# A change to a kernel

A Trainium2 kernel in Tile. Each change is traced through the code before it is run; then its result is given, and at the end why.

## The inputs

From the reference program:

~~~python
D_MODEL = 1024
BATCH = 1
SEQ = 1024
DEPTH = 2
CHUNK = 64
D_MIX = D_MODEL
GROUP_W = D_MIX // 4
NORM_EPS = 1e-6
MASK_VALUE = -1e30
GATE_FLOOR = 1e-20
A_KERNEL = 31
B_HEADS = 4
B_DK = GROUP_W // B_HEADS
B_DV = GROUP_W // B_HEADS
C_HEADS = 4
C_HEADDIM = GROUP_W // C_HEADS
C_GROUPS = 2
C_STATE = 128
C_CONV = 4
C_XBC = GROUP_W + 2 * C_GROUPS * C_STATE
D_HEADS = 4
D_Q_RANK = 256
D_KV_RANK = 128
D_NOPE = 64
D_ROPE = 32
D_VDIM = GROUP_W // D_HEADS
ROPE_THETA = 10000.0
Q_BLOCK = 128
IN_SPLITS = (GROUP_W, GROUP_W, GROUP_W,
             GROUP_W, GROUP_W, GROUP_W, GROUP_W,
             C_XBC, C_HEADS, GROUP_W,
             D_Q_RANK, D_KV_RANK, D_ROPE, GROUP_W)
N_IN = sum(IN_SPLITS)
kernel_name = 'hymba_style_streaming_hybrid_trunk'
~~~

The reference program's inputs, by name, type and shape:

~~~text
x: float32 [1, 1024, 1024]
positions: int32 [1, 1024]
pre_norm_g: float32 [2, 1024]
post_norm_g: float32 [2, 1024]
w_in: float32 [2, 1024, 3492]
w_out: float32 [2, 1024, 1024]
a_dw_w: float32 [2, 31, 256]
a_dw_b: float32 [2, 256]
a_ln_g: float32 [2, 256]
a_ln_b: float32 [2, 256]
a_pw_w: float32 [2, 256, 256]
a_pw_b: float32 [2, 256]
b_lb_logits: float32 [2, 256]
b_norm_g: float32 [2, 256]
c_conv_w: float32 [2, 4, 768]
c_conv_b: float32 [2, 768]
c_dt_bias: float32 [2, 4]
c_a_log: float32 [2, 4]
c_d: float32 [2, 4]
c_norm_g: float32 [2, 256]
d_qa_g: float32 [2, 256]
d_qb_w: float32 [2, 256, 384]
d_kva_g: float32 [2, 128]
d_kvb_w: float32 [2, 128, 512]
~~~

## The kernel

This version passes the check below. Parts that the changes do not touch are left out, as marked.

~~~python
import math
from contextlib import ExitStack
import numpy as np
import concourse.bass as bass
import concourse.tile as tile
from concourse import mybir
from concourse._compat import with_exitstack
F32 = mybir.dt.float32
F32R = mybir.dt.float32r
BF16 = mybir.dt.bfloat16
I32 = mybir.dt.int32
U8 = mybir.dt.uint8
AF = mybir.ActivationFunctionType
ALU = mybir.AluOpType
AX = mybir.AxisListType
PSUM = bass.MemoryType.PSUM
DRAM = bass.MemoryType.DRAM
NBLK = 19
NK4 = 6
NT1, NT15, NT2 = 7, 3, 4
P = 128
S = 1024
D = 1024
NT = S // P
SMA = ("psg", "ptp", "pty", "pab", "pcb", "psV", "ptA")
KD = D // P
L = 2
ND = 416
NV = 260
EPS = 1e-6
ORDER = list(range(NT))[::-1]
LN_EPS = 1e-5
SCALE = 96.0 ** -0.5
PLAN = {
    "v": (0, 21, 8), "a": (21, 62, 41), "fq": (62, 105, 41), "dt": (70, 80, 9), "conv": (45, 320, 120),
    "gb": (105, 127, 21), "b": (108, 250, 132), "ga": (127, 168, 21), "gd": (168, 209, 21), "gc": (209, 250, 21),
    "x": (250, 311, 61.5), "at": (325, 390, 17), "c": (312, 393, 48.2), "d": (314, 398, 72),
    "att": (402, 510, 144.8), "w": (400, 500, 8),
}
C_DWW, C_DWB, C_LNG, C_LNB = 0, 62, 64, 66
C_CW, C_CB = 68, 92
C_BG, C_CG, C_QAG, C_KVG = 98, 100, 102, 104
C_LB = 105
NCOL = 109
R_PWB, R_DTB, R_ALOG, R_D = 0, 256, 260, 264
NROW = 268
@with_exitstack
def trunk_kernel(ctx, tc, x, pos, pre_g, post_g, wd, wv, w256, wo, cols, rows, pw, qb, kvb,
                 ident, tri, lmask, invf, negmask, halfrow, bones, out):
    nc = tc.nc
    V, A, T, G = nc.vector, nc.scalar, nc.tensor, nc.gpsimd
    cst = ctx.enter_context(tc.tile_pool(name="cst", bufs=1))
    lay = ctx.enter_context(tc.tile_pool(name="lay", bufs=1))
    wst = ctx.enter_context(tc.tile_pool(name="wst", bufs=2))
    dram = ctx.enter_context(tc.tile_pool(name="scr", bufs=1, space=DRAM))
    pbig = ctx.enter_context(tc.tile_pool(name="pbig", bufs=2, space=PSUM))
    psm = ctx.enter_context(tc.tile_pool(name="psm", bufs=2, space=PSUM))
    def big(name):
        return pbig.tile([P, 1024], F32, tag="big", name=name)
    def sm(name):
        tag = "smA" if name in SMA else "smB"
        return psm.tile([P, 512], F32, tag=tag, name=name)
    idn = cst.tile([P, P], F32, name="idn")
    nc.sync.dma_start(out=idn, in_=ident)
    trit = cst.tile([P, P], F32, name="trit")
    nc.gpsimd.dma_start(out=trit, in_=tri)
    msk = cst.tile([P, 576], U8, name="msk")
    nc.gpsimd.dma_start(out=msk, in_=lmask)
    negb = cst.tile([P, P], BF16, name="negb")
    nc.gpsimd.dma_start(out=negb, in_=negmask)
    halfb = cst.tile([1, 192], BF16, name="halfb")
    nc.gpsimd.dma_start(out=halfb, in_=halfrow)
    ones = cst.tile([P, P], F32, name="ones")
    G.memset(ones, 1.0)
    bon = cst.tile([P, 2], F32, name="bon")
    nc.gpsimd.dma_start(out=bon, in_=bones)
    eps = cst.tile([P, 2], F32, name="eps")
    G.memset(eps[:, 0:1], EPS)
    G.memset(eps[:, 1:2], LN_EPS)
    hpi = cst.tile([P, 1], F32, name="hpi")
    G.memset(hpi, math.pi / 2)
    def rstd(out_, ms, e=0):
        A.activation(out_, ms, AF.Ln, bias=eps[:, e:e + 1])
        A.activation(out_, out_, AF.Exp, scale=-0.5)
    cosT = cst.tile([P, NT, 2, 16], F32, name="cosT")
    sinT = cst.tile([P, NT, 2, 16], F32, name="sinT")
    with tc.tile_pool(name="rot", bufs=1) as rp:
        posi = rp.tile([P, NT], I32, name="posi")
        nc.sync.dma_start(out=posi, in_=pos)
        posf = rp.tile([P, NT], F32, name="posf")
        V.tensor_copy(posf, posi)
        inv = rp.tile([P, 16], F32, name="inv")
        nc.sync.dma_start(out=inv, in_=invf.partition_broadcast(P))
        ang = rp.tile([P, NT, 16], F32, name="ang")
        V.tensor_tensor(ang, posf.unsqueeze(2).to_broadcast([P, NT, 16]),
                        inv.unsqueeze(1).to_broadcast([P, NT, 16]), op=ALU.mult)
        nn = rp.tile([P, NT, 16], F32, name="nn")
        V.tensor_scalar(nn, ang, 1.0 / (2 * math.pi), 12582912.0, op0=ALU.mult, op1=ALU.add)
        V.tensor_scalar(nn, nn, -12582912.0, None, op0=ALU.add)
        c1 = 6.28125
        c2 = float(np.float32(np.float64(2 * math.pi - c1)).view(np.uint32) & np.uint32(0xFFFFF000)) if False else 0.0019350051879882812
        c3 = float(2 * math.pi - c1 - c2)
        for c in (c1, c2, c3):
            V.scalar_tensor_tensor(ang, nn, -c, ang, op0=ALU.mult, op1=ALU.add)
        V.tensor_scalar(ang, ang, 3.1415925, -3.1415925, op0=ALU.min, op1=ALU.max)
        A.activation(sinT[:, :, 1, :], ang, AF.Sin)
        V.scalar_tensor_tensor(ang, ang, -1.0, ang, op0=ALU.mult, op1=ALU.max)
        A.activation(cosT[:, :, 0, :], ang, AF.Sin, scale=-1.0, bias=hpi)
        V.tensor_copy(cosT[:, :, 1, :], cosT[:, :, 0, :])
        V.tensor_scalar(sinT[:, :, 0, :], sinT[:, :, 1, :], -1.0, None, op0=ALU.mult)
    ysp = dram.tile([S, D], F32, name="ysp")
    xsp = dram.tile([S, D], F32, name="xsp")
    gsp = dram.tile([S, D], F32, name="gsp")
    acsp = dram.tile([NT * 4, P], F32, name="acsp")
    def split(hi, lo, src):
        A.copy(hi, src)
        V.tensor_tensor(lo, src, hi.bitcast(F32), op=ALU.subtract)
    def load_chunk(l, which, idx=0, spare=None):
        hs, ls = [], []
        if which == "d":
            parts, kk, n = 4, 2, ND
        elif which == "v":
            parts, kk, n = 2, 4, NV
        else:
            parts, kk, n = 2, 4, 256
        for q in range(parts):
            src = wd[l, q] if which == "d" else wv[l, q] if which == "v" else w256[l, idx, q]
            raw = wst.tile([P, kk, n], F32, tag="raw", name="raw")
            nc.sync.dma_start(out=raw, in_=src)
            if spare is not None and q == parts - 1:
                h = spare.tile([P, kk, n], F32R, tag="k4", name="wh4", bufs=NK4)
                lo = spare.tile([P, kk, n], F32R, tag="k4", name="wl4", bufs=NK4)
            else:
                h = wst.tile([P, kk, n], F32R, tag="wh", name="wh", bufs=3)
                lo = wst.tile([P, kk, n], F32R, tag="wl", name="wl", bufs=3)
            split(h, lo, raw)
            for k in range(kk):
                hs.append(h[:, k, :])
                ls.append(lo[:, k, :])
        return hs, ls
    def proj_tok(hT, hs, ls, i, n, ps):
        hh, hl = hT
        for k in range(KD):
            a = hh[:, k, i * P:(i + 1) * P]
            b = hl[:, k, i * P:(i + 1) * P]
            T.matmul(ps[:, :n], a, hs[k], start=(k == 0), stop=False)
            T.matmul(ps[:, :n], a, ls[k], start=False, stop=False)
            T.matmul(ps[:, :n], b, hs[k], start=False, stop=(k == KD - 1))
    def proj_feat(hT, hs, ls, m, ps):
        hh, hl = hT
        for k in range(KD):
            w = hs[k][:, m * P:(m + 1) * P]
            wl = ls[k][:, m * P:(m + 1) * P]
            for h in range(2):
                T.matmul(ps[:, h * 512:(h + 1) * 512], w, hh[:, k, h * 512:(h + 1) * 512],
                         start=(k == 0), stop=False)
            for h in range(2):
                T.matmul(ps[:, h * 512:(h + 1) * 512], w, hl[:, k, h * 512:(h + 1) * 512],
                         start=False, stop=False)
            for h in range(2):
                T.matmul(ps[:, h * 512:(h + 1) * 512], wl, hh[:, k, h * 512:(h + 1) * 512],
                         start=False, stop=(k == KD - 1))
            yield 1.28
    def pre_norm(pool, xt, gpre, hT, i):
        hh, hl = hT
        hn = pool.tile([P, D], F32, tag="hn", name="hn", bufs=2)
        ss = pool.tile([P, 1], F32, tag="ss", name="ss", bufs=4)
        A.activation(hn, xt, AF.Square, scale=1.0 / 32, accum_out=ss)
        rstd(ss, ss)
        V.scalar_tensor_tensor(hn, xt, ss, gpre, op0=ALU.mult, op1=ALU.mult)
        for g in range(2):
            ps = sm("pst")
            for k in range(4):
                T.transpose(ps[:, k * P:(k + 1) * P], hn[:, (g * 4 + k) * P:(g * 4 + k + 1) * P], idn)
            split(hh[:, g * 4:g * 4 + 4, i * P:(i + 1) * P], hl[:, g * 4:g * 4 + 4, i * P:(i + 1) * P],
                  ps.rearrange("p (k t) -> p k t", k=4))
    class Thread:
        def __init__(self, gen, start, end, total):
            self.gen, self.start, self.span, self.total = gen, start, end - start, total
            self.done = 0.0
        def pos(self):
            return self.start + self.span * self.done / self.total
    def weave(threads, until):
        while threads:
            t = min(threads, key=Thread.pos)
            if t.pos() > until:
                return
            w = next(t.gen, None)
            if w is None:
                threads.remove(t)
            else:
                t.done += w
    sides = ["left", "right"]
    hpool = tc.alloc_tile_pool(name="h0", bufs=1, side="left")
    hT = (hpool.tile([P, KD, S], F32R, name="hh0"), hpool.tile([P, KD, S], F32R, name="hl0"))
    with tc.tile_pool(name="x0", bufs=4, side="right") as xp:
        gpre = xp.tile([P, D], F32, tag="gpre", name="gpre", bufs=1)
        nc.gpsimd.dma_start(out=gpre, in_=pre_g[0].partition_broadcast(P))
        for i in range(NT):
            xt = xp.tile([P, D], F32, tag="xt", name="xt")
            (nc.sync if i % 2 == 0 else nc.scalar).dma_start(out=xt, in_=x[i * P:(i + 1) * P, :])
            pre_norm(xp, xt, gpre, hT, i)
    for l in range(L):
        my, other = sides[l % 2], sides[1 - l % 2]
        col = lay.tile([P, NCOL], F32, tag="col", name="col")
        nc.gpsimd.dma_start(out=col, in_=cols[l])
        row = lay.tile([P, NROW], F32, tag="row", name="row")
        nc.gpsimd.dma_start(out=row, in_=rows[l].partition_broadcast(P))
        br = tc.alloc_tile_pool(name=f"br{l}", bufs=1, side=other)
        pwt = br.tile([P, 2, 256], F32, tag="pwt", name="pwt")
        qbt = br.tile([P, 2, 384], F32, tag="qbt", name="qbt")
        kvt = br.tile([P, 512], F32, tag="kvt", name="kvt")
        def shaped(t, shape):
            if shape is not None and len(shape) == 3:
                t = t.rearrange("p (a b) -> p a b", a=shape[1])
            elif shape is not None and len(shape) == 4:
                t = t.rearrange("p (a b c) -> p a b c", a=shape[1], b=shape[2])
            return t
        def blk(name, n=512, shape=None, parts=P):
            return shaped(br.tile([parts, n], F32, tag="blk", name=name, bufs=NBLK, padded_shape=[P, 544]), shape)
        def k4(name, shape=None):
            return shaped(br.tile([P, S], F32, tag="k4", name=name, bufs=NK4), shape)
        def tmp(n, name, shape=None, parts=P):
            tag, cap, nb = ("t1k", 256, NT1) if n <= 256 else ("t15", 384, NT15) if n <= 384 else ("t2k", 512, NT2)
            return shaped(br.tile([parts, n], F32, tag=tag, name=name, bufs=nb, padded_shape=[P, cap]), shape)
        def small(n, name, bufs=2, shape=None):
            return shaped(br.tile([P, n], F32, tag=name, name=name, bufs=bufs), shape)
        def rows4(dt_, c, g):
            return dt_[g * 512:(g + 1) * 512, c * 256:(c + 1) * 256].rearrange("(j p) n -> p j n", p=P)
        gates = {}
        def gate(idx, c, keep=False):
            hs, ls = load_chunk(l, "w", idx)
            for g in range(2):
                gt = k4("gt", (P, 4, 256)) if keep else None
                for j in range(4):
                    ps = sm("psg")
                    proj_tok(hT, hs, ls, g * 4 + j, 256, ps)
                    if not keep and j % 2 == 0:
                        gt = tmp(512, "gt", (P, 2, 256))
                    A.copy(gt[:, j if keep else j % 2, :], ps[:, :256])
                    if not keep and j % 2 == 1:
                        A.activation(gt, gt, AF.Silu)
                        nc.gpsimd.dma_start(out=rows4(gsp, c, g)[:, j - 1:j + 1, :], in_=gt)
                    yield 2.6
                if keep:
                    A.activation(gt, gt, AF.Silu)
                    gates[c, g] = gt
                yield 0.1
        def get_gate(c, g):
            if (c, g) in gates:
                return gates[c, g]
            gt = k4("gl", (P, 4, 256))
            nc.gpsimd.dma_start(out=gt, in_=rows4(gsp, c, g))
            return gt
        def put_y(c, g, gt):
            nc.gpsimd.dma_start(out=rows4(ysp, c, g), in_=gt)
        dtr = small(32, "dtr", 1, (P, NT, 4))
        vB = []
        def th_v():
            hs, ls = load_chunk(l, "v")
            for i in range(NT):
                if i % 2 == 0:
                    vt = blk("vB", 512, (P, 2, 256))
                ps = sm("psV")
                proj_tok(hT, hs, ls, i, NV, ps)
                A.copy(vt[:, i % 2, :], ps[:, :256])
                V.tensor_copy(dtr[:, i, :], ps[:, 256:260])
                vB.append(vt[:, i % 2, :])
                yield 1
        dt, da, nacs = small(32, "dt", 1, (P, NT, 4)), small(32, "da", 1, (P, NT, 4)), small(32, "nacs", 1)
        wdec, dcy, ecs = (small(32, n_, 1, (P, NT, 4)) for n_ in ("wdec", "dcy", "ecs"))
        def th_dt():
            def bc4(ap):
                return ap.unsqueeze(1).to_broadcast([P, NT, 4])
            dta, dtb = small(32, "dta", 1, (P, NT, 4)), small(32, "dtb", 1, (P, NT, 4))
            nega = small(4, "nega", 1)
            V.tensor_tensor(dtr, dtr, bc4(row[:, R_DTB:R_DTB + 4]), op=ALU.add)
            V.scalar_tensor_tensor(dta, dtr, -1.0, dtr, op0=ALU.mult, op1=ALU.max)
            A.activation(dta, dta, AF.Exp, scale=-1.0)
            A.activation(nega, row[:, R_ALOG:R_ALOG + 4], AF.Exp)
            V.tensor_scalar(nega, nega, -1.0, None, op0=ALU.mult)
            V.tensor_scalar(dtb, dta, 2.0, None, op0=ALU.add)
            V.reciprocal(dtb, dtb)
            V.tensor_tensor(dta, dta, dtb, op=ALU.mult)
            V.tensor_tensor(dtb, dta, dta, op=ALU.mult)
            V.tensor_scalar(dt, dtb, 1.0 / 17, 1.0 / 15, op0=ALU.mult, op1=ALU.add)
            yield 1
            for n in (13, 11, 9, 7, 5, 3, 1):
                V.tensor_tensor(dt, dt, dtb, op=ALU.mult)
                V.tensor_scalar(dt, dt, 1.0 / n, None, op0=ALU.add)
                yield 1
            V.scalar_tensor_tensor(dt, dt, 2.0, dta, op0=ALU.mult, op1=ALU.mult)
            V.scalar_tensor_tensor(dt, dtr, 0.0, dt, op0=ALU.max, op1=ALU.add)
            V.tensor_tensor(da, dt, bc4(nega), op=ALU.mult)
            pcs = sm("pcs")
            daf = da.rearrange("p t h -> p (t h)")
            T.matmul(pcs[:, 0:32], trit, daf, start=True, stop=True)
            T.matmul(pcs[:, 32:64], ones, daf, start=True, stop=True)
            V.tensor_scalar(nacs, pcs[:, 0:32], -1.0, None, op0=ALU.mult)
            V.tensor_tensor(wdec.rearrange("p t h -> p (t h)"), pcs[:, 32:64], nacs, op=ALU.add)
            A.activation(wdec, wdec, AF.Exp)
            A.activation(dcy.rearrange("p t h -> p (t h)"), pcs[:, 32:64], AF.Exp)
            A.activation(ecs.rearrange("p t h -> p (t h)"), pcs[:, 0:32], AF.Exp)
            acs = small(32, "acs", 1)
            V.tensor_copy(acs, pcs[:, 0:32])
            pct = sm("pct")
            T.transpose(pct[0:32, 0:P], acs, idn)
            acT = br.tile([32, P], F32, tag="acT", name="acT")
            V.tensor_copy(acT, pct[0:32, 0:P])
            nc.gpsimd.dma_start(out=acsp, in_=acT)
            yield 1
        hpads, ca = {}, {}
        def th_a():
            nc.gpsimd.dma_start(out=pwt, in_=pw[l])
            for m in range(2):
                hs, ls = load_chunk(l, "w", 2 + m)
                ps = big("psA")
                yield from proj_feat(hT, hs, ls, 0, ps)
                sg = k4("sg")
                A.activation(sg, ps, AF.Sigmoid)
                ps = big("psA")
                yield from proj_feat(hT, hs, ls, 1, ps)
                for h in range(2):
                    hp = blk("hpad", 542)
                    if h == 0:
                        G.memset(hp[:, 0:30], 0.0)
                        V.tensor_tensor(hp[:, 30:542], ps[:, 0:512], sg[:, 0:512], op=ALU.mult)
                    else:
                        V.tensor_tensor(hp, ps[:, 482:1024], sg[:, 482:1024], op=ALU.mult)
                    hpads[m, h] = hp
        def th_conv():
            for m in range(2):
                w = [col[:, C_DWW + m * 31 + k:C_DWW + m * 31 + k + 1] for k in range(31)]
                for h in range(2):
                    hp = hpads[m, h]
                    t = blk("ca")
                    A.activation(t, hp[:, 30:542], AF.Identity, scale=w[30], bias=col[:, C_DWB + m:C_DWB + m + 1])
                    for k in range(30):
                        V.scalar_tensor_tensor(t, hp[:, k:k + 512], w[k], t, op0=ALU.mult, op1=ALU.add)
                        yield 1
                    ca[m, h] = t
        def th_atail():
            for g in range(2):
                mv = small(8, "mvA", 2, (P, 4, 2))
                pts = []
                gt = get_gate(0, g)
                for j in range(4):
                    pt = sm("ptA")
                    for m in range(2):
                        T.transpose(pt[:, m * P:(m + 1) * P], ca[m, g][:, j * P:(j + 1) * P], idn)
                    st = small(6, "stA", 2)
                    V.bn_stats(st, pt[:, 0:256])
                    V.bn_aggr(mv[:, j, :], st)
                    hn = tmp(256, "hnA")
                    A.copy(hn, pt[:, 0:256])
                    pts.append(hn)
                    yield 1
                rstd(mv[:, :, 1], mv[:, :, 1], 1)
                yield 0.5
                for j in range(4):
                    hn = pts[j]
                    V.tensor_scalar(hn, hn, mv[:, j, 0:1], mv[:, j, 1:2], op0=ALU.subtract, op1=ALU.mult)
                    pt2 = sm("pt2A")
                    hs_ = tmp(256, "hsA", (P, 2, P))
                    for m in range(2):
                        T.transpose(pt2[:, m * P:(m + 1) * P], hn[:, m * P:(m + 1) * P], idn)
                        A.activation(hs_[:, m, :], pt2[:, m * P:(m + 1) * P], AF.Silu,
                                     scale=col[:, C_LNG + m:C_LNG + m + 1], bias=col[:, C_LNB + m:C_LNB + m + 1])
                    py = sm("pyA")[:, 0:256]
                    for m in range(2):
                        T.matmul(py, hs_[:, m, :], pwt[:, m, :], start=(m == 0), stop=(m == 1))
                    V.tensor_tensor(hn, py, row[:, R_PWB:R_PWB + 256], op=ALU.add)
                    V.tensor_tensor(gt[:, j, :], hn, gt[:, j, :], op=ALU.mult)
                    yield 1
                put_y(0, g, gt)
        qp, kr_, fg = {}, {}, {}
        def th_fq():
            lbt = small(6, "lbt", 1)
            if l > 0:
                lg = col[:, C_LB:C_LB + 4]
                V.tensor_tensor(lbt[:, 0:2], lg[:, 0:2], lg[:, 2:4], op=ALU.max)
                for d in range(2):
                    V.tensor_tensor(lbt[:, 2 + 2 * d:4 + 2 * d], lg[:, 2 * d:2 * d + 2], lbt[:, 0:2], op=ALU.subtract)
                A.activation(lbt[:, 2:6], lbt[:, 2:6], AF.Exp)
                V.tensor_tensor(lbt[:, 0:2], lbt[:, 2:4], lbt[:, 4:6], op=ALU.add)
                V.reciprocal(lbt[:, 0:2], lbt[:, 0:2])
                for d in range(2):
                    V.tensor_tensor(lbt[:, 2 + 2 * d:4 + 2 * d], lbt[:, 2 + 2 * d:4 + 2 * d], lbt[:, 0:2], op=ALU.mult)
                V.tensor_tensor(lbt[:, 0:2], lbt[:, 2:4], lbt[:, 4:6], op=ALU.add)
                V.tensor_tensor(lbt[:, 0:2], lbt[:, 0:2], lbt[:, 2:4], op=ALU.subtract)
                V.tensor_scalar(lbt[:, 2:4], lbt[:, 0:2], -1.0, 1.0, op0=ALU.mult, op1=ALU.add)
            for m in range(2):
                hs, ls = load_chunk(l, "w", m)
                ps = big("psF")
                yield from proj_feat(hT, hs, ls, 0, ps)
                for h in range(2):
                    hp_ = ps[:, h * 512:(h + 1) * 512]
                    f, k_ = blk("fg"), blk("krb")
                    A.activation(f, hp_, AF.Sigmoid)
                    A.activation(k_, hp_, AF.Sigmoid, scale=-1.0)
                    if l > 0:
                        lb, om = lbt[:, m:m + 1], lbt[:, 2 + m:3 + m]
                        V.tensor_scalar(f, f, om, lb, op0=ALU.mult, op1=ALU.add)
                        V.tensor_scalar(k_, k_, om, None, op0=ALU.mult)
                    V.tensor_scalar(f, f, 1e-20, None, op0=ALU.max)
                    fg[m, h], kr_[m, h] = f, k_
                ps = big("psQ")
                yield from proj_feat(hT, hs, ls, 1, ps)
                for h in range(2):
                    qp[m, h] = blk("qp")
                    A.copy(qp[m, h], ps[:, h * 512:(h + 1) * 512])
        def th_b():
# ... lines 413 to 418 left out
            for g in range(2):
# ... lines 420 to 440 left out
                for lev in range(7):
# ... lines 442 to 446 left out
                    for m in range(2):
# ... lines 448 to 462 left out
                        V.tensor_tensor(nx, pv[:, :, 0], pv[:, :, 1], op=ALU.mult)
                        nxt.append(nx)
                        yield 2
                    for c in range(2):
                        V.copy_predicated(
                            amat[c].rearrange("p a (b o u) -> p a b o u", o=2, u=u)[:, :, :, 1, :],
                            msk[:, lev * 64:(lev + 1) * 64].rearrange("p (b u) -> p b u", u=u).unsqueeze(1).to_broadcast([P, 8, nb, u]),
                            pl[:, c * 512:(c + 1) * 512].rearrange("p (a b u) -> p a b u", a=8, u=u))
                    yield 1
                    prev = nxt
                    toff += w // 2
                for m in range(2):
                    G.tensor_tensor(qp[m, g], qz[m][:, 0, :], qz[m][:, 1, :], op=ALU.add)
                gt = get_gate(1, g)
                ms = small(16, "msB", 2)
                for t_ in range(4):
                    i = g * 4 + t_
                    csl = slice(t_ * P, (t_ + 1) * P)
                    po = sm("poB")[:, 0:256]
                    for h in range(4):
                        m, r = h // 2, h % 2
                        T.matmul(po[:, h * 64:(h + 1) * 64], amat[t_ // 2][:, (t_ % 2) * 4 + m * 2 + r, :],
                                 vB[i][:, h * 64:(h + 1) * 64], start=(h == 0), stop=False, skip_group_check=True)
                    for m in range(2):
                        T.matmul(po[:, m * P:(m + 1) * P], qp[m, g][:, csl], stB[:, m, :],
                                 start=False, stop=(m == 1), skip_group_check=True)
                    if i < NT - 1:
                        ptk = sm("ptkB")
                        for m in range(2):
                            T.transpose(ptk[:, m * P:(m + 1) * P], kr_[m, g][:, csl], idn)
                        kt = tmp(256, "ktB")
                        A.copy(kt, ptk[:, 0:256])
                        pS = sm("pSB")
                        for h in range(4):
                            r0 = (h % 2) * 64
                            T.matmul(pS[r0:r0 + 64, (h // 2) * 64:(h // 2) * 64 + 64], kt[:, h * 64:(h + 1) * 64],
                                     vB[i][:, h * 64:(h + 1) * 64], start=True, stop=True)
                        for m in range(2):
                            for r in range(2):
                                rs, cs = slice(r * 64, r * 64 + 64), slice(r * 64, r * 64 + 64)
                                V.scalar_tensor_tensor(stB[rs, m, cs], stB[rs, m, cs], prev[m][rs, t_:t_ + 1],
                                                       pS[rs, m * 64:(m + 1) * 64], op0=ALU.mult, op1=ALU.add)
                    sq = tmp(256, "sqB", (P, 4, 64))
                    A.activation(sq, po.rearrange("p (h d) -> p h d", h=4), AF.Square, scale=1.0 / 8)
                    V.tensor_reduce(ms[:, t_ * 4:t_ * 4 + 4], sq, AX.X, ALU.add)
                    V.tensor_tensor(gt[:, t_, :], po, gt[:, t_, :], op=ALU.mult)
                    yield 5
                rstd(ms, ms)
                gv = gt.rearrange("p j (h d) -> p (j h) d", h=4)
                V.tensor_tensor(gv, gv, ms.unsqueeze(2).to_broadcast([P, 16, 64]), op=ALU.mult)
                put_y(1, g, gt)
                yield 1
        xbc = []
        def th_x():
            for ch in range(3):
                hs, ls = load_chunk(l, "w", 4 + ch)
                for m in range(2):
                    b = ch * 2 + m
                    ps = big("psx")
                    yield from proj_feat(hT, hs, ls, m, ps)
                    w = [col[:, C_CW + b * 4 + k:C_CW + b * 4 + k + 1] for k in range(4)]
                    xh = []
                    for h in range(2):
                        xp_ = blk("xpad", 515)
                        if h == 0:
                            G.memset(xp_[:, 0:3], 0.0)
                            A.copy(xp_[:, 3:515], ps[:, 0:512])
                        else:
                            A.copy(xp_, ps[:, 509:1024])
                        t = blk(f"xbc{b}")
                        A.activation(t, ps[:, h * 512:(h + 1) * 512], AF.Identity, scale=w[3], bias=col[:, C_CB + b:C_CB + b + 1])
                        for k in range(3):
                            V.scalar_tensor_tensor(t, xp_[:, k:k + 512], w[k], t, op0=ALU.mult, op1=ALU.add)
                        A.activation(t, t, AF.Silu)
                        xh.append(t)
                    xbc.append(xh)
        def th_c():
            hst = small(256, "hst", 1)
            G.memset(hst, 0.0)
            for g4 in range(2):
                gt = get_gate(2, g4)
                ms = small(8, "msc", 2)
                for j in range(4):
# ... lines 546 to 596 left out
                    jk = br.tile([P, 256], BF16, tag="jk", name="jkC", bufs=1)
# ... lines 598 to 608 left out
        def th_d():
            nc.gpsimd.dma_start(out=qbt, in_=qb[l])
            nc.gpsimd.dma_start(out=kvt, in_=kvb[l])
            for kb in range(2):
                V.tensor_scalar(qbt[:, kb, :], qbt[:, kb, :], col[:, C_QAG + kb:C_QAG + kb + 1], None, op0=ALU.mult)
            V.tensor_scalar(kvt, kvt, col[:, C_KVG:C_KVG + 1], None, op0=ALU.mult)
            hs, ls = load_chunk(l, "d", spare=br)
            for i in range(NT):
                g = i // 4
                if i % 4 == 0:
                    for h in range(4):
                        kT[h, g] = blk("kT", parts=96)
                    for c in range(2):
                        cqT[c, g] = blk("cqT")
                if i % 2 == 0:
                    vt = blk("vD", 512, (P, 8, 64))
                vD[i] = vt[:, (i % 2) * 4:(i % 2) * 4 + 4, :]
                csl = slice((i % 4) * P, (i % 4 + 1) * P)
                pd_ = big("psd")
                ps, pt = pd_[:, 0:512], pd_[:, 512:1024]
                proj_tok(hT, hs, ls, i, ND, ps)
                ms = small(2, "msd", 3)
                cn = tmp(384, "cn")
                jd = br.tile([P, 384], BF16, tag="jd", name="jd", bufs=1)
                A.copy(cn, ps[:, 0:384])
                krd = small(32, "krd", 2, (P, 2, 16))
                V.tensor_copy(krd.rearrange("p a j -> p (a j)"), ps[:, 384:416])
                A.activation(jd[:, 0:256], cn[:, 0:256], AF.Square, scale=1.0 / 16, accum_out=ms[:, 0:1])
                A.activation(jd[:, 256:384], cn[:, 256:384], AF.Square, scale=128.0 ** -0.5, accum_out=ms[:, 1:2])
                rstd(ms, ms)
                V.tensor_copy(rq[:, i:i + 1], ms[:, 0:1])
                for c in range(3):
                    T.transpose(pt[:, c * P:(c + 1) * P], cn[:, c * P:(c + 1) * P], idn)
                ckT = small(P, "ckT", 2)
                V.tensor_copy(ckT, pt[:, 256:384])
                for c in range(2):
                    A.copy(cqT[c, g][:, csl], pt[:, c * P:(c + 1) * P])
                yield 6
                pk_ = big("pk")
                pk, ptk = pk_[:, 0:512], pk_[:, 512:1024]
                T.matmul(pk, ckT, kvt, start=True, stop=True)
                pkv = pk.rearrange("p (h d) -> p h d", h=4)
                kk = tmp(384, "kk", (P, 4, 96))
                A.mul(kk[:, :, 0:64], pkv[:, :, 0:64], ms[:, 1:2])
                A.mul(vD[i], pkv[:, :, 64:128], ms[:, 1:2])
                k1, k2 = small(32, "kr1", 2, (P, 2, 16)), small(32, "kr2", 2, (P, 2, 16))
                V.tensor_tensor(k1, krd, cosT[:, i], op=ALU.mult)
                for a in range(2):
                    V.tensor_tensor(k2[:, a, :], krd[:, 1 - a, :], sinT[:, i, a, :], op=ALU.mult)
                V.tensor_tensor(k1, k1, k2, op=ALU.add)
                V.tensor_copy(kk[:, :, 64:96],
                              k1.rearrange("p a j -> p (a j)").unsqueeze(1).to_broadcast([P, 4, 32]))
                for h in range(4):
                    T.transpose(ptk[0:96, h * P:(h + 1) * P], kk[:, h, :], idn)
                for h in range(4):
                    (V.tensor_copy if h % 2 else A.copy)(kT[h, g][:, csl], ptk[0:96, h * P:(h + 1) * P])
                yield 3
        qTs = {}
        def th_q():
            for i in ORDER:
# ... lines 669 to 685 left out
                qTt = br.tile([96, 4, P], F32, tag="qTt", name="qTt", bufs=2)
# ... lines 687 to 689 left out
        def th_att():
            q_steps = th_q()
            next(q_steps)
            for i in ORDER:
# ... lines 694 to 727 left out
                V.tensor_tensor(yv, po.rearrange("p (h d) -> p h d", h=4),
                                sume.unsqueeze(2).to_broadcast([P, 4, 64]), op=ALU.mult)
                V.tensor_tensor(y, y, gt, op=ALU.mult)
                nc.gpsimd.dma_start(out=ysp[i * P:(i + 1) * P, 768:1024], in_=y)
                yield 0.1
        wo_t = {}
        def th_w():
            wh, wl = wo_t["h"], wo_t["l"]
            for k in range(KD):
                raw = wst.tile([P, D], F32, tag="raw", padded_shape=[P, 1040], name="rawo")
                nc.sync.dma_start(out=raw, in_=wo[l, k * P:(k + 1) * P, :])
                if k in (2, 3, 4, 5):
                    gc = col[:, C_BG + k - 2:C_BG + k - 1]
                    A.activation(wh[:, k, :], raw, AF.Copy, scale=gc)
                    V.scalar_tensor_tensor(wl[:, k, :], raw, gc, wh[:, k, :].bitcast(F32), op0=ALU.mult, op1=ALU.subtract)
                else:
                    split(wh[:, k, :], wl[:, k, :], raw)
                yield 1
        ths = [Thread(g, *w) for g, w in (
            (th_v(), PLAN["v"]), (th_a(), PLAN["a"]), (th_fq(), PLAN["fq"]), (th_dt(), PLAN["dt"]),
            (th_conv(), PLAN["conv"]), (gate(7, 1), PLAN["gb"]), (th_b(), PLAN["b"]),
            (gate(8, 0), PLAN["ga"]), (gate(9, 3), PLAN["gd"]), (gate(10, 2), PLAN["gc"]),
            (th_x(), PLAN["x"]), (th_atail(), PLAN["at"]), (th_c(), PLAN["c"]), (th_d(), PLAN["d"]))]
        weave(ths, PLAN["d"][1] + 0.5)
        hpool.release()
        wpool = tc.alloc_tile_pool(name=f"wo{l}", bufs=1, side=my)
        wo_t["h"] = wpool.tile([P, KD, D], F32R, name=f"woh{l}")
        wo_t["l"] = wpool.tile([P, KD, D], F32R, name=f"wol{l}")
        ths += [Thread(th_att(), *PLAN["att"]), Thread(th_w(), *PLAN["w"])]
        weave(ths, 1e9)
        ys, zs = {}, {}
        def out_a(i, pool):
            yt = pool()
            nc.sync.dma_start(out=yt, in_=ysp[i * P:(i + 1) * P, :])
            yh = wst.tile([P, KD, P], F32R, tag="wh", padded_shape=[P, KD, 130], name="yh", bufs=3)
            yl = wst.tile([P, KD, P], F32R, tag="wl", padded_shape=[P, KD, 130], name="yl", bufs=3)
            for g in range(2):
                pt = sm("pty")
                for k in range(4):
                    T.transpose(pt[:, k * P:(k + 1) * P], yt[:, (g * 4 + k) * P:(g * 4 + k + 1) * P], idn)
                split(yh[:, g * 4:g * 4 + 4, :], yl[:, g * 4:g * 4 + 4, :], pt.rearrange("p (k t) -> p k t", k=4))
            ys[i] = yh, yl
        def out_b(i):
            yh, yl = ys[i]
            wh, wl = wo_t["h"], wo_t["l"]
            pz = big("pz")
            for k in range(KD):
                for a, w in ((yh, wh), (yh, wl), (yl, wh)):
                    for n in range(2):
                        T.matmul(pz[:, n * 512:(n + 1) * 512], a[:, k, :], w[:, k, n * 512:(n + 1) * 512],
                                 start=(k == 0 and a is yh and w is wh), stop=(k == KD - 1 and a is yl))
            zs[i] = pz
# ... lines 780 to 783 left out
        if l + 1 < L:
            hpool = tc.alloc_tile_pool(name=f"h{l + 1}", bufs=1, side=other)
            hTn = (hpool.tile([P, KD, S], F32R, name=f"hh{l + 1}"), hpool.tile([P, KD, S], F32R, name=f"hl{l + 1}"))
        else:
            hpool, hTn = None, None
        op = tc.alloc_tile_pool(name=f"op{l}", bufs=1, side=my)
        gpost = op.tile([P, D], F32, tag="gpost", name="gpost")
        nc.gpsimd.dma_start(out=gpost, in_=post_g[l].partition_broadcast(P))
        if l + 1 < L:
            gpre = op.tile([P, D], F32, tag="gpre", name="gpre")
            nc.gpsimd.dma_start(out=gpre, in_=pre_g[l + 1].partition_broadcast(P))
        def out_c(i):
            pz = zs[i]
            tsl = slice(i * P, (i + 1) * P)
            xt = op.tile([P, D], F32, tag="xt", name="xt", bufs=2)
            nc.gpsimd.dma_start(out=xt, in_=(x if l == 0 else xsp)[tsl, :])
            zt = op.tile([P, D], F32, tag="zt", name="zt", bufs=1)
            ss = op.tile([P, 1], F32, tag="ss", name="ssz", bufs=4)
            A.activation(zt, pz, AF.Square, scale=1.0 / 32, accum_out=ss)
            rstd(ss, ss)
            V.scalar_tensor_tensor(zt, pz, ss, gpost, op0=ALU.mult, op1=ALU.mult)
            V.tensor_tensor(xt, xt, zt, op=ALU.add)
            if l + 1 < L:
                nc.gpsimd.dma_start(out=xsp[tsl, :], in_=xt)
                pre_norm(op, xt, gpre, hTn, i)
            else:
                nc.sync.dma_start(out=out[tsl, :], in_=xt)
        for n, i in enumerate(ORDER):
            if n > 0:
                out_b(i)
            if n + 2 < NT:
                out_a(ORDER[n + 2], lambda: op.tile([P, D], F32, tag="yt", name="yt", bufs=2))
            out_c(i)
        op.release()
        wpool.release()
        hT = hTn
def pin_tables(nc):
    both = {AF.Exp, AF.Ln}
    plain = {AF.Copy, AF.Identity, AF.Square}
    end = nc.cur_bb.bb.instructions
    for f in nc.m.functions:
        for b in f.blocks:
            cur, k = None, 0
            while k < len(b.instructions):
                i = b.instructions[k]
                fn = getattr(i, "func", None) if type(i).__name__ == "InstActivation" else None
                if fn is not None and fn not in plain:
                    if fn in both and cur != "both":
                        nc.scalar.preload_act_table_set("natural_log_exp_and_others")
# ... lines 833 to 836 left out
def prepare(inputs):
# ... lines 838 to 848 left out
    w256 = np.stack([np.concatenate([w_in[:, :, s:s + P], w_in[:, :, t:t + P]], axis=2)
                     .reshape(L, 2, 4, P, 256).transpose(0, 1, 3, 2, 4) for s, t in pairs], axis=1)
    def blk(v):
        return v.reshape(L, -1, P).transpose(0, 2, 1)
    cols = np.zeros((L, P, NCOL), np.float32)
# ... lines 854 to 866 left out
    rows = np.concatenate([a["a_pw_b"], a["c_dt_bias"], a["c_a_log"], a["c_d"]], axis=1)
# ... lines 868 to 879 left out
    invf = (np.float32(10000.0) ** (-np.arange(0, 32, 2, dtype=np.float32) / np.float32(32))).astype(np.float32)
# ... lines 881 to 891 left out
def kernel(**inputs):
# ... lines 893 to 896 left out
    for name, v in prepare(inputs).items():
        v = np.ascontiguousarray(v)
        arrays[f"in_{name}_dram"] = v
        args.append(nc.dram_tensor(f"in_{name}_dram", v.shape, mybir.dt.from_np(v.dtype), kind="ExternalInput").ap())
    args.append(nc.dram_tensor("out_0_dram", (S, D), F32, kind="ExternalOutput").ap())
# ... lines 902 to 906 left out
TCKW = dict(schedule_with_timeline_sim=True)
~~~

## The check

Each version is built for the chip and then run in the instruction-level simulator with its race detector on. The run must end, and the outputs must be finite and agree with the reference within bounds. A version can fail by a data race, a semaphore race, a deadlock, NaN or inf, wrong values, a read of memory that it has not written, or a refusal by the build. The simulator fills memory that was never written with NaN and refuses most reads of bytes that still belong to an earlier tile. Tile gives a tile its slot at its first write; tiles of one tag take their slots in the order in which the code first writes them, while other ready work may be reordered; a deadlock over slots is found when the kernel is built.

## Change 1, to the kernel above

~~~diff
--- before.py
+++ after.py
@@ -33,9 +33,9 @@
 SCALE = 96.0 ** -0.5
 PLAN = {
     "v": (0, 21, 8), "a": (21, 62, 41), "fq": (62, 105, 41), "dt": (70, 80, 9), "conv": (45, 320, 120),
-    "gb": (105, 127, 21), "b": (108, 250, 132), "ga": (127, 168, 21), "gd": (168, 209, 21), "gc": (209, 250, 21),
-    "x": (250, 311, 61.5), "at": (325, 390, 17), "c": (312, 393, 48.2), "d": (314, 398, 72),
-    "att": (402, 510, 144.8), "w": (400, 500, 8),
+    "gb": (105, 127, 21), "b": (108, 250, 60), "ga": (127, 168, 21), "gc": (168, 209, 21), "gd": (314, 390, 21),
+    "x": (250, 311, 61.5), "at": (325, 390, 22), "c": (312, 393, 48.2), "d": (314, 398, 72),
+    "rot": (300, 301, 1), "att": (402, 510, 144.8), "w": (400, 500, 8),
 }
 C_DWW, C_DWB, C_LNG, C_LNB = 0, 62, 64, 66
 C_CW, C_CB = 68, 92
@@ -61,7 +61,7 @@
         tag = "smA" if name in SMA else "smB"
         return psm.tile([P, 512], F32, tag=tag, name=name)
     idn = cst.tile([P, P], F32, name="idn")
-    nc.sync.dma_start(out=idn, in_=ident)
+    nc.gpsimd.dma_start(out=idn, in_=ident)
     trit = cst.tile([P, P], F32, name="trit")
     nc.gpsimd.dma_start(out=trit, in_=tri)
     msk = cst.tile([P, 576], U8, name="msk")
@@ -84,30 +84,6 @@
         A.activation(out_, out_, AF.Exp, scale=-0.5)
     cosT = cst.tile([P, NT, 2, 16], F32, name="cosT")
     sinT = cst.tile([P, NT, 2, 16], F32, name="sinT")
-    with tc.tile_pool(name="rot", bufs=1) as rp:
-        posi = rp.tile([P, NT], I32, name="posi")
-        nc.sync.dma_start(out=posi, in_=pos)
-        posf = rp.tile([P, NT], F32, name="posf")
-        V.tensor_copy(posf, posi)
-        inv = rp.tile([P, 16], F32, name="inv")
-        nc.sync.dma_start(out=inv, in_=invf.partition_broadcast(P))
-        ang = rp.tile([P, NT, 16], F32, name="ang")
-        V.tensor_tensor(ang, posf.unsqueeze(2).to_broadcast([P, NT, 16]),
-                        inv.unsqueeze(1).to_broadcast([P, NT, 16]), op=ALU.mult)
-        nn = rp.tile([P, NT, 16], F32, name="nn")
-        V.tensor_scalar(nn, ang, 1.0 / (2 * math.pi), 12582912.0, op0=ALU.mult, op1=ALU.add)
-        V.tensor_scalar(nn, nn, -12582912.0, None, op0=ALU.add)
-        c1 = 6.28125
-        c2 = float(np.float32(np.float64(2 * math.pi - c1)).view(np.uint32) & np.uint32(0xFFFFF000)) if False else 0.0019350051879882812
-        c3 = float(2 * math.pi - c1 - c2)
-        for c in (c1, c2, c3):
-            V.scalar_tensor_tensor(ang, nn, -c, ang, op0=ALU.mult, op1=ALU.add)
-        V.tensor_scalar(ang, ang, 3.1415925, -3.1415925, op0=ALU.min, op1=ALU.max)
-        A.activation(sinT[:, :, 1, :], ang, AF.Sin)
-        V.scalar_tensor_tensor(ang, ang, -1.0, ang, op0=ALU.mult, op1=ALU.max)
-        A.activation(cosT[:, :, 0, :], ang, AF.Sin, scale=-1.0, bias=hpi)
-        V.tensor_copy(cosT[:, :, 1, :], cosT[:, :, 0, :])
-        V.tensor_scalar(sinT[:, :, 0, :], sinT[:, :, 1, :], -1.0, None, op0=ALU.mult)
     ysp = dram.tile([S, D], F32, name="ysp")
     xsp = dram.tile([S, D], F32, name="xsp")
     gsp = dram.tile([S, D], F32, name="gsp")
@@ -161,10 +137,9 @@
                 T.matmul(ps[:, h * 512:(h + 1) * 512], wl, hh[:, k, h * 512:(h + 1) * 512],
                          start=False, stop=(k == KD - 1))
             yield 1.28
-    def pre_norm(pool, xt, gpre, hT, i):
+    def pre_norm(hn, xt, gpre, hT, i):
         hh, hl = hT
-        hn = pool.tile([P, D], F32, tag="hn", name="hn", bufs=2)
-        ss = pool.tile([P, 1], F32, tag="ss", name="ss", bufs=4)
+        ss = lay.tile([P, 1], F32, tag="ss", name="ss", bufs=4)
         A.activation(hn, xt, AF.Square, scale=1.0 / 32, accum_out=ss)
         rstd(ss, ss)
         V.scalar_tensor_tensor(hn, xt, ss, gpre, op0=ALU.mult, op1=ALU.mult)
@@ -193,19 +168,10 @@
     sides = ["left", "right"]
     hpool = tc.alloc_tile_pool(name="h0", bufs=1, side="left")
     hT = (hpool.tile([P, KD, S], F32R, name="hh0"), hpool.tile([P, KD, S], F32R, name="hl0"))
-    with tc.tile_pool(name="x0", bufs=4, side="right") as xp:
-        gpre = xp.tile([P, D], F32, tag="gpre", name="gpre", bufs=1)
-        nc.gpsimd.dma_start(out=gpre, in_=pre_g[0].partition_broadcast(P))
-        for i in range(NT):
-            xt = xp.tile([P, D], F32, tag="xt", name="xt")
-            (nc.sync if i % 2 == 0 else nc.scalar).dma_start(out=xt, in_=x[i * P:(i + 1) * P, :])
-            pre_norm(xp, xt, gpre, hT, i)
     for l in range(L):
         my, other = sides[l % 2], sides[1 - l % 2]
         col = lay.tile([P, NCOL], F32, tag="col", name="col")
-        nc.gpsimd.dma_start(out=col, in_=cols[l])
         row = lay.tile([P, NROW], F32, tag="row", name="row")
-        nc.gpsimd.dma_start(out=row, in_=rows[l].partition_broadcast(P))
         br = tc.alloc_tile_pool(name=f"br{l}", bufs=1, side=other)
         pwt = br.tile([P, 2, 256], F32, tag="pwt", name="pwt")
         qbt = br.tile([P, 2, 384], F32, tag="qbt", name="qbt")
@@ -257,8 +223,24 @@
         dtr = small(32, "dtr", 1, (P, NT, 4))
         vB = []
         def th_v():
-            hs, ls = load_chunk(l, "v")
+            vorder = ORDER if l > 0 else list(range(NT))
+            if l == 0:
+                gpre = k4("gpre")
+                xts = []
+                for i in range(NT):
+                    xts.append(k4("xt"))
+                    (nc.sync if i % 2 == 0 else nc.scalar).dma_start(out=xts[i], in_=x[i * P:(i + 1) * P, :])
+                    if i == 0:
+                        nc.scalar.dma_start(out=gpre, in_=pre_g[0].partition_broadcast(P))
+                    if i == 1:
+                        hs, ls = load_chunk(l, "v")
+            else:
+                hs, ls = load_chunk(l, "v")
+            nc.gpsimd.dma_start(out=row, in_=rows[l].partition_broadcast(P))
+            nc.gpsimd.dma_start(out=col, in_=cols[l])
             for i in range(NT):
+                if l == 0:
+                    pre_norm(k4("hn"), xts[i], gpre, hT, i)
                 if i % 2 == 0:
                     vt = blk("vB", 512, (P, 2, 256))
                 ps = sm("psV")
@@ -342,8 +324,7 @@
         def th_atail():
             for g in range(2):
                 mv = small(8, "mvA", 2, (P, 4, 2))
-                pts = []
-                gt = get_gate(0, g)
+                hn = k4("hnA", (P, 4, 256))
                 for j in range(4):
                     pt = sm("ptA")
                     for m in range(2):
@@ -351,28 +332,52 @@
                     st = small(6, "stA", 2)
                     V.bn_stats(st, pt[:, 0:256])
                     V.bn_aggr(mv[:, j, :], st)
-                    hn = tmp(256, "hnA")
-                    A.copy(hn, pt[:, 0:256])
-                    pts.append(hn)
+                    A.copy(hn[:, j, :], pt[:, 0:256])
                     yield 1
                 rstd(mv[:, :, 1], mv[:, :, 1], 1)
-                yield 0.5
                 for j in range(4):
-                    hn = pts[j]
-                    V.tensor_scalar(hn, hn, mv[:, j, 0:1], mv[:, j, 1:2], op0=ALU.subtract, op1=ALU.mult)
+                    V.tensor_scalar(hn[:, j, :], hn[:, j, :], mv[:, j, 0:1], mv[:, j, 1:2], op0=ALU.subtract, op1=ALU.mult)
+                yield 1
+                hs_ = k4("hsA", (P, 2, 512))
+                for m in range(2):
                     pt2 = sm("pt2A")
-                    hs_ = tmp(256, "hsA", (P, 2, P))
-                    for m in range(2):
-                        T.transpose(pt2[:, m * P:(m + 1) * P], hn[:, m * P:(m + 1) * P], idn)
-                        A.activation(hs_[:, m, :], pt2[:, m * P:(m + 1) * P], AF.Silu,
-                                     scale=col[:, C_LNG + m:C_LNG + m + 1], bias=col[:, C_LNB + m:C_LNB + m + 1])
+                    for j in range(4):
+                        T.transpose(pt2[:, j * P:(j + 1) * P], hn[:, j, m * P:(m + 1) * P], idn)
+                    A.activation(hs_[:, m, :], pt2, AF.Silu,
+                                 scale=col[:, C_LNG + m:C_LNG + m + 1], bias=col[:, C_LNB + m:C_LNB + m + 1])
+                    yield 1
+                gt = get_gate(0, g)
+                for j in range(4):
                     py = sm("pyA")[:, 0:256]
                     for m in range(2):
-                        T.matmul(py, hs_[:, m, :], pwt[:, m, :], start=(m == 0), stop=(m == 1))
-                    V.tensor_tensor(hn, py, row[:, R_PWB:R_PWB + 256], op=ALU.add)
-                    V.tensor_tensor(gt[:, j, :], hn, gt[:, j, :], op=ALU.mult)
+                        T.matmul(py, hs_[:, m, j * P:(j + 1) * P], pwt[:, m, :], start=(m == 0), stop=(m == 1))
+                    V.tensor_tensor(hn[:, j, :], py, row[:, R_PWB:R_PWB + 256], op=ALU.add)
+                    V.tensor_tensor(gt[:, j, :], hn[:, j, :], gt[:, j, :], op=ALU.mult)
                     yield 1
                 put_y(0, g, gt)
+        def th_rot():
+            posi = br.tile([P, NT], I32, tag="posi", name="posi")
+            nc.gpsimd.dma_start(out=posi, in_=pos)
+            posf = small(NT, "posf", 1)
+            V.tensor_copy(posf, posi)
+            inv = small(16, "inv", 1)
+            nc.gpsimd.dma_start(out=inv, in_=invf.partition_broadcast(P))
+            ang = tmp(128, "ang", (P, NT, 16))
+            V.tensor_tensor(ang, posf.unsqueeze(2).to_broadcast([P, NT, 16]),
+                            inv.unsqueeze(1).to_broadcast([P, NT, 16]), op=ALU.mult)
+            nn = tmp(128, "nn", (P, NT, 16))
+            V.tensor_scalar(nn, ang, 1.0 / (2 * math.pi), 12582912.0, op0=ALU.mult, op1=ALU.add)
+            V.tensor_scalar(nn, nn, -12582912.0, None, op0=ALU.add)
+            c1, c2 = 6.28125, 0.0019350051879882812
+            for c in (c1, c2, 2 * math.pi - c1 - c2):
+                V.scalar_tensor_tensor(ang, nn, -c, ang, op0=ALU.mult, op1=ALU.add)
+            V.tensor_scalar(ang, ang, 3.1415925, -3.1415925, op0=ALU.min, op1=ALU.max)
+            V.scalar_tensor_tensor(nn, ang, -1.0, ang, op0=ALU.mult, op1=ALU.max)
+            A.activation(sinT[:, :, 1, :], ang, AF.Sin)
+            A.activation(cosT[:, :, 0, :], nn, AF.Sin, scale=-1.0, bias=hpi)
+            V.tensor_copy(cosT[:, :, 1, :], cosT[:, :, 0, :])
+            V.tensor_scalar(sinT[:, :, 0, :], sinT[:, :, 1, :], -1.0, None, op0=ALU.mult)
+            yield 1
         qp, kr_, fg = {}, {}, {}
         def th_fq():
             lbt = small(6, "lbt", 1)
@@ -747,7 +752,7 @@
             (th_v(), PLAN["v"]), (th_a(), PLAN["a"]), (th_fq(), PLAN["fq"]), (th_dt(), PLAN["dt"]),
             (th_conv(), PLAN["conv"]), (gate(7, 1), PLAN["gb"]), (th_b(), PLAN["b"]),
             (gate(8, 0), PLAN["ga"]), (gate(9, 3), PLAN["gd"]), (gate(10, 2), PLAN["gc"]),
-            (th_x(), PLAN["x"]), (th_atail(), PLAN["at"]), (th_c(), PLAN["c"]), (th_d(), PLAN["d"]))]
+            (th_x(), PLAN["x"]), *([(th_rot(), PLAN["rot"])] if l == 0 else []), (th_atail(), PLAN["at"]), (th_c(), PLAN["c"]), (th_d(), PLAN["d"]))]
         weave(ths, PLAN["d"][1] + 0.5)
         hpool.release()
         wpool = tc.alloc_tile_pool(name=f"wo{l}", bufs=1, side=my)
@@ -805,7 +810,8 @@
             V.tensor_tensor(xt, xt, zt, op=ALU.add)
             if l + 1 < L:
                 nc.gpsimd.dma_start(out=xsp[tsl, :], in_=xt)
-                pre_norm(op, xt, gpre, hTn, i)
+                hn = op.tile([P, D], F32, tag="hn", name="hn", bufs=2)
+                pre_norm(hn, xt, gpre, hTn, i)
             else:
                 nc.sync.dma_start(out=out[tsl, :], in_=xt)
         for n, i in enumerate(ORDER):
~~~

### Trace

1. Hunks in order.
- PLAN: "b" total 132→60, "gc" to 168–209, "gd" to 314–390, "at" total 22, new "rot". Alters only the issue order from `weave`.
- `idn` load moves to the gpsimd queue; F32 to F32.
- The "rot" pool block is removed; `cosT`, `sinT` are no longer written up front.
- `pre_norm` takes `hn` from its caller; `ss` comes from `lay`, tag "ss", bufs=4.
- The "x0" pool is removed (tags gpre, xt, hn, ss); the `col`/`row` loads leave the loop head.
- `th_v`: for l == 0, `gpre`, eight `xt` and eight `hn` come from `k4` (tag "k4", NK4 = 6); `row`/`col` are loaded here; `vorder` is set.
- `th_atail`: `hn` and `hs_` become k4 tiles; `pt2` is a full 512-column bank; `get_gate` moves later.
- `th_rot`: the rotary tables, computed through tiles in `br`, tags posi, posf, inv, t1k.
- Thread list: `th_rot` for l == 0.
- `out_c`: `hn` from `op`, tag "hn", bufs=2.

2. First writes of tag "k4" in `th_v`, l = 0. `k4` is `br.tile([P, S], F32, tag="k4", name=name, bufs=NK4)`, so six slots whatever the name. `th_v` starts at position 0 and is the first thread `weave` runs, so no k4 tile exists before it. The first segment, in code order:
- i = 0: `dma_start(out=xts[i], ...)` writes xt0, slot 1; `nc.scalar.dma_start(out=gpre, ...)` writes gpre, slot 2.
- i = 1: xt1, slot 3. `load_chunk(l, "v")` has `spare=None`, so it uses raw, wh and wl, not k4.
- i = 2, 3, 4: xt2, xt3, xt4, slots 4, 5, 6. All six are now taken.
- i = 5, 6, 7: xt5, xt6, xt7 each need a released slot.
- Second loop, i = 0: `pre_norm(k4("hn"), xts[i], gpre, hT, i)`; hn0 is first written by `A.activation(hn, xt, AF.Square, ...)`.
The order of first writes is xt0, gpre, xt1 … xt7, hn0, hn1 … hn7. hn0 is the tenth tile of the tag.

3. Can any of the six holders be released before hn0 is written? A tile is released after its last accessor.
- xt_i (i = 0..4) is read by `A.activation(hn, xt, AF.Square, scale=1.0 / 32, accum_out=ss)` and by `V.scalar_tensor_tensor(hn, xt, ss, gpre, ...)`. Both instructions write hn_i, so both need hn_i to hold a slot.
- gpre is read by the `scalar_tensor_tensor` of every i up to 7, and is held until hn7 has been written.
No holder has a last reader that avoids an `hn` tile. In the old code `hn` had its own tag with bufs=2 in pool "x0", so xt0 could be consumed while xt4 waited; that separation went with the removed block.

4. The cycle. xt5's load waits for a free k4 slot. A slot frees only when some xt_i is released, which needs hn_i written. hn0's first write comes after those of xt5, xt6 and xt7 in the tag's order, so it waits on xt5's load. The loop is xt5 → release of xt0 → write of hn0 → xt5.

5. Does reordering break it? Other ready work may move, but first writes within one tag keep code order. Even without that order, the loads of xt0..xt4 and gpre depend on nothing, fill all six slots, and leave hn0 none. The code needs 1 + 8 + 1 = 10 slots live at hn0's first write against 6. The queues do not matter: xt5 is on `nc.scalar`, xt6 on `nc.sync`, and the wait is on slots. This is a deadlock over slots, independent of timing, and such a deadlock is found at the build.

6. Could a refusal come while the code is being traced, before scheduling?
- `idn` on gpsimd: same dtype on both sides, DRAM to SBUF, a plain copy.
- `nc.scalar.dma_start(out=gpre, in_=pre_g[0].partition_broadcast(P))`: the source repeats, the destination names each element once. The Trainium skill, "DMA: Bandwidth & Descriptors", allows a repeating source and ties only cast and accumulate to GpSimd; neither is used here.
- `tmp(128, "ang", (P, NT, 16))`: 128 = 8 × 16, tag t1k, cap 256. `small(NT, "posf", 1)` is [P, 8], matching `posi`.
- `vorder` is assigned and never read; both loops use `range(NT)`, so `vB` keeps its order.
- `ss` in `lay`: four slots, each used inside one `pre_norm` call.
- Space: new tags are posi, posf, inv and ss, each a few dozen bytes per partition; `hn` in `op` keeps the tag, shape and bufs it had. The "x0" and "rot" pools vanish.
All of these operands are legal on the printed lines.

7. `col` and `row`. Their loads sit in `th_v`'s first segment, issued at position 0. The first readers are `th_conv` at 45, `th_fq` at 62 and `th_dt` at 70, all later. For l = 1 the new tiles take the single slots at that write, once layer 0's readers are done. Written before read.

8. `cosT`/`sinT`. `th_rot` runs at 300, a single segment; `th_d` reads `cosT[:, i]` from 314 on. `nn` now takes |ang| by `V.scalar_tensor_tensor(nn, ang, -1.0, ang, ... max)` after its last use in the range reduction, and `ang` stays signed for the sine. The same values result, and layer 1 reads the `cst` tiles unchanged.

9. `th_atail` indices. `hn[:, j, :]` is token block j with 256 channels. `pt2[:, j*P:(j+1)*P]` gets the transpose of `hn[:, j, m*P:(m+1)*P]`: four blocks, 512 fp32, one bank, all written before the Silu reads `pt2`. `hs_[:, m, j*P:(j+1)*P]` is channels by tokens, the right lhsT for `pwt[:, m, :]`. The arithmetic matches the old form.

10. k4 pressure from 325 on. `th_d`'s spare takes 2 (`wh4`, `wl4`), `th_c`'s `gt` 1, `th_atail` 3 (`hnA`, `hsA`, `gl`): six of six, with release at g boundaries deciding. `gate(9, 3)` now also loads wh/wl (bufs=3) while `th_d` holds three of each, both starting at 314, a second possible slot cycle. The bodies of `th_b` and `th_c` are partly left out, so their k4 use and the effect of the "b" total are not settled here. Both lie far after step 4.

11. Gate order. "gc" ends at 209, before `th_c` at 312; "gd" ends by 390, inside the first `weave` limit of 398.5, so before `hpool.release()` and `th_att`. `gsp` is written before it is read.

12. Weighing. The k4 cycle of steps 2–5 lies in the first segment of layer 0, follows from printed lines alone and holds on every schedule. The pressure in step 10 is only possible, later, and of the same kind. No operand or space fault was found ahead of it. The forecast is that the build stops on a slot deadlock: xt5's load waits for a k4 slot that only hn0's write could free.

Verdict before the run: it deadlocks (chance of passing: 3 in 100).

### Result

The version deadlocked.

~~~text
DeadlockException: Deadlock detected!
Tile xt_142 (needed by I-143, InstDMACopy from kernel.py::232) is waiting for a slot of tag 'k4' of pool 'br0' (bufs=6); all of that tag's slots are held by gpre_118, xt_119, xt_122, xt_136, xt_138, xt_140.
Tile row_5887 (needed by I-5914, InstDMACopy from kernel.py::239) is waiting for a slot of tag 'row' (without tag= or offset=, a tile's tag is its name) of pool 'lay' (bufs=1); all of that tag's slots are held by row_103.
Tile col_5886 (needed by I-5915, InstDMACopy from kernel.py::240) is waiting for a slot of tag 'col' (without tag= or offset=, a tile's tag is its name) of pool 'lay' (bufs=1); all of that tag's slots are held by col_102.
Tile wh_539 (needed by I-541, InstTensorCopy from kernel.py::92) is waiting for a slot of tag 'wh' (without tag= or offset=, a tile's tag is its name) of pool 'wst' (bufs=3); all of that tag's slots are held by wh_126, wh_132, wh_533.
Tile raw_654 (needed by I-655, InstDMACopy from kernel.py::105) is waiting for a slot of tag 'raw' (without tag= or offset=, a tile's tag is its name) of pool 'wst' (bufs=2); all of that tag's slots are held by raw_537, raw_648.
If the tiles on a line above must be live at the same time, raise bufs= for their tag or give some of them another tag.
  line 908, in kernel: with tile.TileContext(nc, schedule_with_timeline_sim=True) as tc:
~~~

## Trying a fix

Steps 2 to 4 found it: xt_142 is xt5; gpre_118 and xt_119 to xt_140 (xt0 to xt4) fill the six k4 slots before hn0. The remaining message lines are likely consequences. Staggered x loads cure it; two PLAN entries risking similar slot cycles are mended.

~~~diff
--- before.py
+++ after.py
@@ -34,5 +34,5 @@
 PLAN = {
     "v": (0, 21, 8), "a": (21, 62, 41), "fq": (62, 105, 41), "dt": (70, 80, 9), "conv": (45, 320, 120),
-    "gb": (105, 127, 21), "b": (108, 250, 60), "ga": (127, 168, 21), "gc": (168, 209, 21), "gd": (314, 390, 21),
+    "gb": (105, 127, 21), "b": (108, 250, 132), "ga": (127, 168, 21), "gc": (168, 209, 21), "gd": (209, 250, 21),
     "x": (250, 311, 61.5), "at": (325, 390, 22), "c": (312, 393, 48.2), "d": (314, 398, 72),
     "rot": (300, 301, 1), "att": (402, 510, 144.8), "w": (400, 500, 8),
@@ -228,7 +228,9 @@
                 gpre = k4("gpre")
                 xts = []
-                for i in range(NT):
+                def load_x(n):
                     xts.append(k4("xt"))
-                    (nc.sync if i % 2 == 0 else nc.scalar).dma_start(out=xts[i], in_=x[i * P:(i + 1) * P, :])
+                    (nc.sync if n % 2 == 0 else nc.scalar).dma_start(out=xts[n], in_=x[n * P:(n + 1) * P, :])
+                for i in range(3):
+                    load_x(i)
                     if i == 0:
                         nc.scalar.dma_start(out=gpre, in_=pre_g[0].partition_broadcast(P))
@@ -242,4 +244,6 @@
                 if l == 0:
                     pre_norm(k4("hn"), xts[i], gpre, hT, i)
+                    if i + 3 < NT:
+                        load_x(i + 3)
                 if i % 2 == 0:
                     vt = blk("vB", 512, (P, 2, 256))
~~~

Live k4 tiles peak at gpre, four xt and one hn: six; every later first write waits only on earlier code. Printed yields of th_b sum to 112, so total 60 ran it past th_x, likely exhausting blk; 132 returns. gate(9, 3) holding two of three wh slots beside th_d risked a cycle through k4 and smA; 209 to 250 is free. Remaining risk: left-out k4 use in th_c beside the three k4 tiles of th_atail, and space. Chance of passing: 82 in 100.

The patched version passed the check.

The run confirms that the patched version passes, though it was not run on a chip. The patch cures the k4 cycle and keeps the loads in `th_v`, but gives up the overlap of `gate(9, 3)` with `th_d`. No run tested the two PLAN edits alone, so their need is unproven. Exhaustion of blk by the "b" total 60 was a guess, since `th_b` and `th_c` are partly left out.

## Why change 1 failed

The rule comes from the check's statement: a tile takes its slot at its first write, and a tag's first writes keep code order. So where a loaded tile and the tile through which its data is consumed share a tag, the loads issued ahead must leave that second tile a slot, unless another holder can be released before it is written. Before the change, pool "x0" protected these lines: `xt` (4), `hn` (2) and `gpre` (1) had separate tags, so a waiting `xt` could not keep `hn` from a slot.

On a chip. The build stops while the instructions are being ordered, so no program exists and nothing reaches a chip.

The trace in hindsight. Steps 2 to 4 decided it, and they hold: the holders, the waiter and the six slots match the message. The result confirms step 6 in that tracing ended without a refusal.

Step 10's second suspicion, `gate(9, 3)` and `th_d` sharing wh/wl, stays open, because the k4 cycle already stops the build in `th_v` and the patched version moves "gd" to 209–250. A version with both at 314 and only `th_v` repaired was not run. Step 10 left the "b" total unsettled as well. The printed yields of `th_b` alone sum to 112, more than 60, but the patched version restores 132, so no run shows what 60 would have done.

To carry over. When a change moves loaded inputs and the tiles computed from them into one shared tag, list that tag's first writes in code order and count the tiles live at the first consumer's output write against `bufs`. Prefetches issued ahead of that write must leave it a slot.
